# A change to a kernel

A Trainium2 kernel in raw Bass. Each change is traced through the code before it is run; then its result is given, and at the end why.

## The inputs

From the reference program:

~~~python
D_MODEL = 2048
BATCH = 1
SEQ = 256
DEPTH = 1
MEM_LEN = 256
XA_HEADS = 4
XA_HEAD_DIM = D_MODEL // XA_HEADS
MIX_WIDTH = D_MODEL
POOL_WIDTH = MIX_WIDTH // 2
POOL_WINDOWS = (2, 4, 8, 16)
POOL_GROUP = POOL_WIDTH // len(POOL_WINDOWS)
DN_HEAD_DIM = 128
DN_WIDTH = MIX_WIDTH - POOL_WIDTH
DN_HEADS = DN_WIDTH // DN_HEAD_DIM
DN_CONV = 4
DN_CHUNK = 64
IN_WIDTH = POOL_WIDTH + 4 * DN_WIDTH + 2 * DN_HEADS
D_FF = 256 * ((8 * D_MODEL // 3 + 255) // 256)
FFN_CONV = 3
EPS = 1e-6
HEAD_DIM = 128
MIX_WIDTH_2 = D_MODEL
NSA_HEADS = MIX_WIDTH_2 // 2 // HEAD_DIM
NSA_KV_GROUPS = 2
NSA_HPG = NSA_HEADS // NSA_KV_GROUPS
MOBA_HEADS = MIX_WIDTH_2 // 2 // HEAD_DIM
CMP_LEN = 32
CMP_STRIDE = 16
CMP_HIDDEN = HEAD_DIM
SEL_LEN = 64
SEL_TOPK = 16
WINDOW = 512
MOBA_BLOCK = 256
MOBA_TOPK = 3
D_FF_2 = 4 * D_MODEL
ROPE_THETA = 10000.0
NSA_Q_CHUNK = 64
MOBA_Q_CHUNK = 16
NSA_Q_W = NSA_HEADS * HEAD_DIM
NSA_KV_W = NSA_KV_GROUPS * HEAD_DIM
NSA_GATE_W = 3 * NSA_HEADS
def setup_inputs(seed=0):
    out = dict(first_inputs(seed))
    for name, value in second_inputs(seed + 1).items():
        if name != "x":
            out[name + "_2"] = value
    return out
def setup_inputs(seed=0):
    import zlib
    import numpy as np
    out = dict(_drawn_inputs(seed))
    spreads = {}
    factors = {'mix_norm_g': 3.356,
     'pool_scale': 4.976,
     'dn_norm_g': 6.804,
     'xa_norm_g': 8.0,
     'mem_norm_g': 8.0,
     'ffn_norm_g': 4.615,
     'ffn_conv_b': 8.0,
     'final_norm_g': 2.804,
     'b_ada_2': 3.421,
     'pre_norm_mix_2': 3.849,
     'post_norm_mix_2': 11.135,
     'cmp_k_pos_2': 8.0,
     'cmp_v_pos_2': 19.36,
     'pre_norm_ffn_2': 3.583,
     'post_norm_ffn_2': 12.682}
    for name, (base, spread) in spreads.items():
        noise = np.random.default_rng([zlib.crc32(name.encode()), seed]).standard_normal(out[name].shape)
        drawn = base * np.exp(spread * noise) if base else spread * noise
        out[name] = __import__('jax').numpy.asarray(drawn.astype(out[name].dtype))
    for name, factor in factors.items():
        out[name] = (out[name] * factor).astype(out[name].dtype)
    return out
~~~

## The kernel

This version passes the check below. Parts that the changes do not touch are left out, as marked.

~~~python
import numpy as np
from contextlib import ExitStack, contextmanager
import concourse.bass as bass
from concourse import mybir
F32 = mybir.dt.float32
F32R = mybir.dt.float32r
ALU = mybir.AluOpType
ACT = mybir.ActivationFunctionType
AX = mybir.AxisListType
P = 128
T = 256
NH = T // P
D = 2048
KT = D // P
# ... lines 15 to 25 left out
NSA_W = 2584
IN2_W = NSA_W + 3 * 1024
W2A = 432
UK = 4
NSLOT = 4
NRING = 4
# ... lines 32 to 108 left out
        q.unit0, q.sub0, q.ev0, q.ada0 = units, subs, evs, adas
# ... lines 110 to 114 left out
        q.sub1, q.ev1, q.ada1 = subs, evs, adas
    assert adas == 24
    return {q.name: q for q in ph}
def program(nc, A, out):
    PH = plan()
    order = list(PH.values())
    with ExitStack() as ctx:
        sems = {}
        def S(name):
            if name not in sems:
                sems[name] = ctx.enter_context(nc.semaphore(name))
            return sems[name]
        def fixed(name, shape, dt=F32):
            return ctx.enter_context(nc.sbuf_tensor(name, shape, dt))
# ... lines 129 to 136 left out
        hhi = fixed("hhi", [P, KT, T], F32R)
# ... lines 138 to 144 left out
        gains = table("gains", KT)
        post_gain = table("post_gain", KT)
        shifts = fixed("shifts", [P, 2, KT])
# ... lines 148 to 152 left out
        cvec = table("cvec")
        csig = fixed("csig", [P, KT])
# ... lines 155 to 158 left out
        fbx = [flat[:, 512 * i:512 * i + 512] for i in range(2)]
# ... lines 160 to 175 left out
        GP = ctx.enter_context(nc.psum_tensor("GP", [P, 4, 512], F32))
        TA = ctx.enter_context(nc.psum_tensor("TA", [P, 1024], F32))
        TB = ctx.enter_context(nc.psum_tensor("TB", [P, 1024], F32))
        norm_banks = [TA[:, 0:512], TA[:, 512:1024], TB[:, 0:512], GP[:, 2, :], GP[:, 3, :]]
        def C(name, lo=0, n=None):
            a, w = CAT[name]
            return cst[:, a + lo:a + (w if n is None else lo + n)]
# ... lines 183 to 248 left out
        xg = ar("xg", [P, NH, D]); fgb = ar("fgb", [P, D]); xn_f = ar("xn_f", [P, NH, D])
        fsums, fsum, fmean, froot, frs = beta, *(s16[0][:, 4 * i:4 * i + 4] for i in range(4))
        ar = Arena()
        p2 = ar("p2", [P, NH, IN2_W])
# ... lines 253 to 308 left out
        def block_end(q, it, b):
            return q.sub0 + it * q.subs + (b + 1) * 2 * q.units
# ... lines 311 to 447 left out
        def attention_dve(dve, link, nm_, us):
            ng = 0
            def mask_max(i):
# ... lines 451 to 466 left out
                nc.vector.tensor_scalar(nm[i % 2], mx[i % 2], -u["scale"], None, ALU.mult).then_inc(N(nm_, "m")[0], 1)
# ... lines 468 to 481 left out
            def lower(i):
                nonlocal ng
                for gr in us[i]["groups"]:
                    dve.wait_ge(*N(nm_, "hi", ng + 1))
                    t = slice(gr["hf"] * P, gr["hf"] * P + P)
                    a = slice(gr["kt0"], gr["kt0"] + 4)
                    nc.vector.tensor_tensor(hlo[:, a, t], v(TB, P)[:, 4 * (ng % 2):4 * (ng % 2) + 4, :],
                                            hhi[:, a, t].bitcast(F32), ALU.subtract).then_inc(N(nm_, "lo")[0], 1)
# ... lines 490 to 514 left out
        def turn_in_act(act, nm_, dst):
            for g in range(4):
                act.wait_ge(*N(nm_, "t", g + 1))
                nc.scalar.copy(dst[:, 4 * g:4 * g + 4, :], v((TA, TB)[g % 2], T)).then_inc(N(nm_, "c")[0], 1)
# ... lines 519 to 524 left out
        def turn_in2(pe, turn, nm_):
            for g, (_, _, cs) in enumerate(columns2(nm_)):
# ... lines 527 to 529 left out
                elif nm_ == "m2":
                    pe.wait_ge(*N("natt", "lo", 4))
                    pe.wait_ge(*N("natt", "c", 12))
                for f, c in enumerate(cs):
                    for h in range(NH):
                        m = turn(tp[:, f * T + h * P:f * T + h * P + P], p2[:, h, c:c + P])
                m.then_inc(N(nm_, "t")[0], 1)
        def turn_in2_act(act, nm_):
            for g, (dst, a, _) in enumerate(columns2(nm_)):
                act.wait_ge(*N(nm_, "t", g + 1))
# ... lines 540 to 548 stand in the diff
            out = {at: list(fs) for at, fs in more.items()}
            for v_, f in table.items():
                t_, at = spot(v_)
                out.setdefault(at, []).append(lambda it, t_=t_, f=f: f() if it == t_ else None)
# ... lines 553 to 616 left out
        def _(g):
# ... lines 618 to 692 left out
            for j, w in enumerate(("cmp_k_w1_2", "cmp_v_w1_2")):
# ... lines 694 to 698 left out
                else:
                    for n, (phase, its, parts) in enumerate((("w_in2a", 3, [(KV0, 2)]),
                                                             ("w_in2a", 3, [(KV0 + 512, 2), (KV0 + 1024, 2), (0, 8)]),
                                                             ("w_in2b", 1, [(QM0, 8)]), ("w_in2b", 2, [(QM0 + 1024, 8)]))):
                        for e in range(2):
                            g.wait_ge(S(f"evac{e}"), 1 + PH[phase].ev0 + its)
# ... lines 705 to 715 left out
        def _(pe):
            def turn(dst, src, n=P):
                return pe.transpose(dst, src, ident[0:n, 0:n] if n != P else ident)
            def product(q, ahi, alo, ready, mid=None, end=None, first=None, points={}):
                def iteration(it, late):
                    for b in range(q.nb):
                        pe.wait_ge(S(f"evac{b % 2}"), it * (q.nb // 2) + (q.ev0 + b // 2 + 1))
                        for u in range(q.units):
                            if b == 0:
                                pe.wait_ge(*ready(u))
                            for s in range(2):
# ... lines 727 to 729 left out
                                for k in range(2):
                                    kt = u * UK + 2 * s + k
# ... lines 732 to 738 left out
                                m.then_inc(S("mm_done"), 1)
# ... lines 740 to 747 left out
                    if q.ada:
                        pe.wait_ge(S("unit_used"), it * (2 * len(q.seq)) + 2 * (q.unit0 + len(q.seq)) + CREDIT)
                        pe.wait_ge(S("ada_read"), it + (q.ada0 + 1))
# ... lines 751 to 773 left out
            def raw_turn(s, k):
                n = 8 * s + k
                X = raws[s][0]
                if s == 0:
                    pe.wait_ge(S(f"x_in{k // 2}"), 16)
                elif s == 1:
                    pe.wait_ge(S("mem_in"), 16)
                elif s == 2:
                    pe.wait_ge(S("evac0"), 1 + PH["mix_out"].ev1)
# ... lines 783 to 793 stand in the diff
            pe.wait_ge(S("early_in"), 16)
            for k in range(4):
                raw_turn(0, k)
            def pool_mean(i):
                if i == 0:
                    pe.wait_ge(S("evac0"), 3)
                    pe.wait_ge(S("evac1"), 2)
# ... lines 801 to 818 left out
            def conv_turn(g):
                end = (1040 + 512 * (g + 1) - 1) // 428
                pe.wait_ge(S("evac0"), 2 + end // 2)
                pe.wait_ge(S("evac1"), 1 + (end + 1) // 2)
# ... lines 823 to 829 left out
            def conv_back(g):
# ... lines 831 to 835 left out
                for h in range(NH):
                    for f in range(4):
                        m = turn(TB[:, h * 512 + f * P:h * 512 + f * P + P], cbuf[g % 3][:, f, h * P:h * P + P])
                m.then_inc(S("cv_b"), 1)
            todo = {0: [lambda: pool_mean(0)], 1: [lambda: conv_turn(0)], 2: [lambda: (pool_out(0), pool_mean(1))],
                    4: [lambda: (pool_out(1), pool_mean(2))], 5: [lambda: conv_turn(1)], 6: [lambda: (pool_out(2), pool_mean(3))],
                    8: [lambda: pool_out(3)], 10: [lambda: conv_back(0)], 13: [lambda: (conv_back(1), conv_turn(2))],
# ... lines 843 to 849 stand in the diff
            def halves(hf):
                if hf:
                    return [GP[:, 2 * i:2 * i + 2, :].rearrange("p a (h b) -> p (a h) b", b=P) for i in range(2)]
                return v(TA, P), v(TB, P)
# ... lines 854 to 856 left out
            for e in range(2):
                pe.wait_ge(S(f"evac{e}"), 1 + PH["wi4"].ev1)
# ... lines 859 to 997 left out
            product(PH["xq"], hhi, hlo, lambda u: (S("norm_lo"), 16 + 2 * u + 2),
                    first=lambda: pe.wait_ge(S("norm_lo"), 24), points={unit_of(k): lambda k=k: key_turn(k) for k in range(4)})
            for e in range(2):
                pe.wait_ge(S(f"evac{e}"), 1 + PH["xq"].ev1)
            pe.wait_ge(S("ada_read"), 1 + PH["xq"].ada1)
# ... lines 1003 to 1005 left out
            product(PH["xo"], hhi, hlo, lambda u: N("xatt", "lo", 8), first=lambda: None,
                    points={unit_of(v_): lambda k=k: raw_turn(3, k) for k, v_ in enumerate((6, 7, 10, 11, 14, 15))})
# ... lines 1008 to 1016 left out
            def ffn1_end(base):
                def f(it):
                    pe.wait_ge(S("evac1"), it + base[0] + 2)
                    pe.wait_ge(S("f1_f"), it + base[1] + 1)
                    if base[1]:
                        pe.wait_ge(S("ada_read"), 1 + PH["down1a"].ada1)
                    for f_ in range(4):
                        for h in range(NH):
                            m = turn(TB[:, f_ * T + h * P:f_ * T + h * P + P], tok[1][:, h, f_ * P:f_ * P + P])
                    m.then_inc(S("f1_tu"), 1)
                return f
            ba, bb = (PH["ffn1a"].ev0, 0), (PH["ffn1b"].ev0, 6)
            rest = product(PH["ffn1a"], bhi, blo, lambda u: (S("norm_lo"), 24 + 2 * u + 2), ffn1_mid(ba), ffn1_end(ba),
                           points={(0, 0, 1): lambda: (raw_turn(3, 6), raw_turn(3, 7))})
            product(PH["down1a"], fhi, flo, lambda u: (S("f1_lo"), u + 2), first=rest)
# ... lines 1032 to 1050 stand in the diff
                    pe.wait_ge(S("rope_done"), 1)
                else:
                    pe.wait_ge(S("cmp_kt"), 1)
                for g in range(2):
                    for h in range(NH):
                        c = 1024 + 256 * j + P * g
                        m = turn(TA[:, g * T + h * P:g * T + h * P + P], p2[:, h, c:c + P])
# ... lines 1058 to 1076 left out
            product(PH["w_in2c"], hhi, hlo, lambda u: (S("norm_lo"), 40),
                    points={(0, 0): lambda: cmp_turn(0), (0, 1): lambda: cmp_first(0),
                            (0, 2): lambda: (cmp_second(0), cmp_turn(1)),
                            (1, 1): lambda: cmp_first(1), (1, 2): lambda: cmp_second(1)})
            for e in range(2):
                pe.wait_ge(S(f"evac{e}"), 1 + PH["w_in2c"].ev1)
            pe.wait_ge(S("ada_read"), 1 + PH["w_in2c"].ada1)
# ... lines 1084 to 1089 left out
            pe.wait_ge(*N("natt", "lo", 4))
# ... lines 1091 to 1096 left out
            product(PH["w_ob"], hhi, hlo, lambda u: N("matt", "lo", 4),
                    points={divmod(i + 1, 4): lambda i=i: gate_row(0, i) for i in range(4)})
            norm("pf2")
            def up2_turn(s, e):
                q = PH[f"up2{s}"]
                def f(it):
                    pe.wait_ge(S(f"evac{e}"), it + q.ev0 + 2)
                    pe.wait_ge(S(f"f2_q{e}"), it + 2 * s + 1)
                    if e and s:
                        pe.wait_ge(S("ada_read"), 1 + PH[f"down2{s - 1}"].ada1)
# ... lines 1107 to 1112 left out
            for s in range(4):
                rest = product(PH[f"up2{s}"], hhi, hlo, lambda u: N("pf2", "lo", 2 * u + 2), up2_turn(s, 0), up2_turn(s, 1))
                product(PH[f"down2{s}"], f2hi, f2lo, lambda u: (S("f2_lo"), 4 * s + u + 3), first=rest,
                        points={(1, *divmod(i + 1, 4)): lambda i=i: gate_row(1, i) for i in range(4)} if s == 3 else {})
        @block.scalar
        def _(act):
            def split_hi(q, it, j):
# ... lines 1120 to 1124 left out
                for s in range(2):
                    act.wait_ge(S("mm_done"), it * q.subs + (q.sub0 + 2 * g + s - NRING + 1) + NRING)
# ... lines 1127 to 1144 left out
            def phase(q, hooks, peel=False, last={}, ahead=True, head={}):
                i0 = order.index(q)
                nq = order[i0 + 1] if i0 + 1 < len(order) and ahead else None
                same = nq is not None and nq.width == q.width and not peel and len(nq.seq) // NSLOT >= 1
                m = q.n if same else q.n - 1
                if head:
                    body(q, 0, (q, 1), {at: hooks.get(at, []) + head.get(at, []) for at in hooks.keys() | head.keys()})
                    with loop(act, m - 1) as i:
                        body(q, i + 1, (q, i + 2), hooks)
                elif m:
                    with loop(act, m) as it:
                        body(q, it, (q, it + 1), hooks)
                if not same:
                    both = {at: hooks.get(at, []) + last.get(at, []) for at in hooks.keys() | last.keys()}
                    body(q, q.n - 1, (nq, 0) if nq is not None else None, both)
            def raw_square(s, hs=(0, 1)):
                if s == 0:
                    for k in range(4):
                        act.wait_ge(S(f"x_in{k}"), 16)
                elif s == 1:
                    act.wait_ge(S("mem_in"), 16)
                else:
                    for e in range(2):
                        act.wait_ge(S(f"evac{e}"), 1 + PH[("mix_out", "xo")[s - 2]].ev1)
                for h in hs:
                    if 2 * s + h:
                        act.wait_ge(S("norm_ss"), 2 * s + h)
                    nc.scalar.activation(square[:, :], raws[s][0][:, h, :], ACT.Square, accum_out=(ss2 if s else ssm[0])[:, h:h + 1]).then_inc(S("norm_ss"), 1)
            def raw_root(s):
                act.wait_ge(S("norm_ms"), s + 1)
                nc.scalar.activation(rt2 if s else ssm[2], ms2 if s else ssm[1], ACT.Sqrt).then_inc(S("norm_rt"), 1)
            def raw_upper(s, k):
                n = 8 * s + k
# ... lines 1178 to 1184 stand in the diff
                    def f(it):
                        e = b % 2
                        act.wait_ge(S("mm_done"), block_end(q, it, b) + NRING)
                        col = (q.nb * it + b) * q.width + base
                        if lastcol is not None and isinstance(it, int) and it == q.n - 1 and b == q.nb - 1:
                            col = lastcol
                        if scale is not None:
                            act.wait_ge(S("raw_rs"), scale + 1)
                            for h in range(NH):
                                m = nc.scalar.activation(dst[:, h, bass.ds(col, q.width)], GP[:, 2 * e + h, 0:q.width], ACT.Copy,
                                                         scale=scale_of[scale][:, h:h + 1])
                        else:
                            m = nc.scalar.copy(dst[:, :, bass.ds(col, q.width)], GP[:, 2 * e:2 * e + 2, 0:q.width])
                        m.then_inc(S(f"evac{e}"), 1)
                    return f
                return {(b + 1) * q.units + LEAD: [hook(b)] for b in range(q.nb)}
            def root_mean(nm_, X, ready, dst):
                for h in range(NH):
                    for w in ready[h]:
                        act.wait_ge(*w)
                    nc.scalar.activation(dst(h), X[:, h, :], ACT.Square, accum_out=ss[:, h:h + 1]).then_inc(N(nm_, "ss")[0], 1)
                    act.wait_ge(*N(nm_, "ms", h + 1))
                    nc.scalar.activation(rt[:, h:h + 1], ms[:, h:h + 1], ACT.Sqrt).then_inc(N(nm_, "rt")[0], 1)
            def evacuated(name):
                return [[(S("evac0"), 1 + PH[name].ev1), (S("evac1"), 1 + PH[name].ev1)], []]
            def norm(nm_, X, ready, between=None):
# ... lines 1211 to 1213 left out
                for g in range(8):
                    q, h = divmod(g, NH)
                    act.wait_ge(*N(nm_, "f", g + 1))
                    nc.scalar.copy(hhi[:, 4 * q:4 * q + 4, h * P:h * P + P], fbx[g % 2].rearrange("p (a b) -> p a b", b=P))\
                        .then_inc(N(nm_, "hi")[0], 1)
            act.wait_ge(S("tab_in"), 16)
            raw_upper(0, 0)
            raw_upper(0, 1)
            split_hi(order[0], 0, 0)
# ... lines 1223 to 1231 stand in the diff
                act.wait_ge(S("gp_ax"), 1)
                nc.scalar.activation(zc, zb, ACT.Exp, scale=-1.0)
                nc.scalar.activation(ea, ea, ACT.Exp).then_inc(S("gp_e"), 1)
            def pool_mean(i):
# ... lines 1236 to 1238 left out
                nc.scalar.copy(mixT[:, :, :], v(TB, T)[:, 0:2, :]).then_inc(S("pool_mix"), 1)
# ... lines 1240 to 1251 left out
            def conv_sigmoid(g):
# ... lines 1253 to 1255 left out
                nc.scalar.activation(csg[:, :, :], cbuf[g % 3][:, :, :], ACT.Sigmoid).then_inc(S("cv_s"), 1)
            def conv_store(g):
                act.wait_ge(S("cv_b"), g + 1)
                c = QKV + 512 * g
                nc.scalar.copy(p1[:, :, c:c + 512], v(TB, 512)).then_inc(S("cv_e"), 1)
            todo = {2: [lambda it: pool_mean(0)], 3: [lambda it: tap(0)], 4: [lambda it: (pool_out(0), pool_mean(1))],
                    6: [lambda it: (pool_out(1), pool_mean(2))], 7: [lambda it: tap(1)],
                    8: [lambda it: (pool_out(2), pool_mean(3), conv_sigmoid(0))], 10: [lambda it: pool_out(3)],
                    11: [lambda it: gate_inputs()], 12: [lambda it: (conv_store(0), conv_sigmoid(1))], 13: [lambda it: gate_exps()],
                    15: [lambda it: (conv_store(1), tap(2))], 19: [lambda it: tap(3)], 20: [lambda it: conv_sigmoid(2)],
                    22: [lambda it: conv_store(2)], 23: [lambda it: tap(4)], 24: [lambda it: conv_sigmoid(3)],
# ... lines 1267 to 1273 stand in the diff
                for at, fs in slots(todo, q.name).items():
                    hooks[at] = hooks.get(at, []) + fs
                phase(q, hooks, ahead=(k < 4))
            conv_sigmoid(5)
            conv_store(5)
            def banks(hf):
                if hf:
                    return [GP[:, 2 * i:2 * i + 2, :].rearrange("p a (h b) -> p (a h) b", b=P) for i in range(2)]
                return v(TA, P), v(TB, P)
            AB = [banks(hf) for hf in range(NH)]
            for hf in range(NH):
                act.wait_ge(S("dn_ms"), hf + 1)
                nc.scalar.activation(r16[hf], m16[hf], ACT.Sqrt).then_inc(S("dn_rt"), 1)
            hp = hhi[:, 0:8, :].rearrange("p (a f) t -> p f a t", f=2)
            for f in range(2):
                nc.scalar.copy(hp[:, f, :, :], p1[:, f, 0:1024].rearrange("p (a t) -> p a t", t=T)).then_inc(S("pool_hi"), 1)
# ... lines 1290 to 1295 left out
            for step in ((0, 1), (2,), (3,)):
                for hf in range(NH):
                    for j in step:
# ... lines 1299 to 1301 left out
                        nc.scalar.copy(DN[hf][("KT", "KBT", "QT", "QT")[j]], AB[hf][j % 2]).then_inc(S("dn_tc"), 1)
            with loop(act, 5) as lv:
                for hf in range(NH):
                    for e in range(2):
                        a = slice(4 * e, 4 * e + 4)
                        act.wait_ge(S("lv_y"), lv * 4 + (2 * hf + e + 1))
                        nc.scalar.copy(DN[hf]["YY"][:, a, :], AB[hf][0][:, a, :]).then_inc(S("lv_yc"), 1)
            for hf in range(NH):
                act.wait_ge(S("dn_uu"), hf + 1)
                nc.scalar.copy(DN[hf]["TT"], AB[hf][0]).then_inc(S("dn_uc"), 1)
                act.wait_ge(S("dn_uw"), hf + 1)
                nc.scalar.copy(DN[hf]["KBT"], AB[hf][1]).then_inc(S("dn_wc"), 1)
            for hf in range(NH):
                act.wait_ge(S("dn_uw"), hf + 1)
                nc.scalar.activation(DN[hf]["LT"], hd(hf, 3), ACT.Sigmoid).then_inc(S("dn_zs"), 1)
            def out_copy(hf):
                act.wait_ge(S("sc_o"), 2 * hf + 2)
                nc.scalar.copy(DN[hf]["MT"], AB[hf][1]).then_inc(S("dn_oc"), 1)
            def out_root(hf):
                act.wait_ge(S("dn_oms"), hf + 1)
                nc.scalar.activation(r16[hf][:, 0:8], m16[hf][:, 0:8], ACT.Sqrt).then_inc(S("dn_ort"), 1)
            def out_upper(hf):
                act.wait_ge(S("dn_yt"), hf + 1)
                nc.scalar.copy(hhi[:, 8:16, hf * P:hf * P + P], AB[0][hf]).then_inc(S("dn_hi"), 1)
# ... lines 1326 to 1341 left out
            def key_copy(k):
                for g in (2 * k, 2 * k + 1):
                    act.wait_ge(S("kx_t"), g + 1)
                    nc.scalar.copy(kTx[:, 2 * g:2 * g + 2, :], raw_bank(g).rearrange("p (a b) -> p a b", b=T)).then_inc(S("kx_c"), 1)
# ... lines 1346 to 1349 left out
            def ffn1(q, fb0):
                def evac(e):
                    def f(it):
                        act.wait_ge(S("mm_done"), block_end(q, it, e) + NRING)
# ... lines 1354 to 1356 left out
                        m.then_inc(S(f"evac{e}"), 1)
                    return f
                def gate(it):
                    act.wait_ge(S("f1_tg"), it + fb0 + 1)
                    act.wait_ge(S("f1_lo"), it + fb0 + 1)
                    for f in range(4):
                        c = 16 * (it + fb0) + 4 * f
                        m = nc.scalar.activation(ft[:, f, :], v(TA, T)[:, f, :], ACT.Identity,
                                                 scale=ffn_w[:, bass.ds(c + 2, 1)], bias=ffn_w[:, bass.ds(c + 3, 1)])
                    m.then_inc(S("f1_a"), 1)
                    act.wait_ge(S("f1_conv"), it + fb0 + 2)
                    nc.scalar.activation(fsg[:, :, :], ft[:, :, :], ACT.Sigmoid).then_inc(S("f1_s"), 1)
                def up(it):
                    act.wait_ge(S("f1_f"), it + fb0 + 2)
                    nc.scalar.copy(fhi[:, bass.ds(4 * it, 4), :], ft[:, :, :]).then_inc(S("f1_hi"), 1)
                return {q.units + LEAD: [evac(0)], 2 * q.units: [gate], 2 * q.units + LEAD: [evac(1), up]}
            phase(PH["ffn1a"], ffn1(PH["ffn1a"], 0), head={3: [lambda it: raw_square(3)],
                                                           4: [lambda it: (raw_upper(3, 6), raw_upper(3, 7), raw_root(3))]})
            phase(PH["down1a"], {})
# ... lines 1376 to 1383 stand in the diff
                                         accum_out=fsums[:, 8 * i + 4 * h + b:8 * i + 4 * h + b + 1]).then_inc(S("norm_ss"), 1)
# ... lines 1385 to 1390 stand in the diff
            nc.scalar.activation(froot, fmean, ACT.Sqrt).then_inc(S("norm_rt"), 1)
            act.wait_ge(S("raw_rs"), 5)
            def pre2_scaled(k):
# ... lines 1394 to 1406 stand in the diff
                    act.wait_ge(S(f"evac{e}"), 1 + PH["w_in2a"].ev1)
                nc.scalar.activation(gates.rearrange("p (a b) -> p a b", b=24), p2[:, :, NSA_W - 24:NSA_W], ACT.Sigmoid)\
                    .then_inc(S("gates"), 1)
            def cmp_copy(j):
# ... lines 1411 to 1413 left out
                nc.scalar.copy(kTc, v(TA, T)[:, 0:2, :]).then_inc(S("cmp_kt"), 1)
            def cmp_sigmoid(j):
                act.wait_ge(S("cmp_hb"), j + 1)
                nc.scalar.activation(hid[:, 31:61], hid[:, 0:30], ACT.Sigmoid).then_inc(S("cmp_sg"), 1)
            def cmp_out(j):
                act.wait_ge(S("cmp_o"), j + 1)
                if j == 0:
                    nc.scalar.copy(kcT, TB[:, 0:30].rearrange("p (a b) -> p a b", b=15)).then_inc(S("cmp_oc"), 1)
                else:
                    nc.scalar.copy(vc, TB[0:CMP_N, 0:256].rearrange("p (a b) -> p a b", b=P)).then_inc(S("cmp_oc"), 1)
            hooks = {3: [lambda it: (nsa_gates(), cmp_copy(0))], 4: [lambda it: cmp_sigmoid(0)],
# ... lines 1425 to 1432 left out
            def gate_copy(n, i):
                act.wait_ge(S("gate_mm"), 4 * n + i + 1)
                nc.scalar.copy(gpb[n][:, 512 * i:512 * i + 512], TA[:, 512 * (i % 2):512 * (i % 2) + 512]).then_inc(S("gpb"), 1)
            phase(PH["w_oa"], store(PH["w_oa"], o2))
            hooks = {3 + i: [lambda it, i=i: gate_copy(0, i)] for i in range(4)}
# ... lines 1438 to 1446 left out
            def up2(q, s):
                def evac(e):
                    def f(it):
                        act.wait_ge(S("mm_done"), block_end(q, it, e) + NRING)
                        nc.scalar.activation(tok2[e][:, :, :], GP[:, 2 * e:2 * e + 2, :], ACT.Relu).then_inc(S(f"evac{e}"), 1)
                    return f
                def square(e):
                    def f(it):
                        act.wait_ge(S(f"f2_t{e}"), it + 2 * s + 1)
                        act.wait_ge(S("f2_lo"), 2 * it + 4 * s + e + 1)
                        nc.scalar.activation(fq2[e][:, :, :], v((TA, TB)[e], T), ACT.Square).then_inc(S(f"f2_q{e}"), 1)
                        act.wait_ge(S(f"f2_q{e}"), it + 2 * s + 2)
                        nc.scalar.copy(f2hi[:, bass.ds(8 * it + 4 * e, 4), :], fq2[e][:, :, :]).then_inc(S("f2_hi"), 1)
# ... lines 1460 to 1467 left out
        def _(dve):
            link = Chain(dve, S("dve_step"))
            TTo = nc.vector.tensor_tensor
            def split_lo(q, it, j):
                kind, b, u = q.seq[j]
                if kind == "a":
                    dve.wait_ge(S(f"raw_in{j % NSLOT}"), 16 * (it * (len(q.seq) // NSLOT) + q.unit0 // NSLOT + j // NSLOT + 1))
                    for k in range(4):
                        kt = 4 * u + k
                        c = csig[:, kt:kt + 1]
                        if kt == 0:
                            dve.wait_ge(S("ada_sum"), it + q.ada0 + 1)
# ... lines 1480 to 1495 left out
            def body(q, it, nxt, hooks):
# ... lines 1497 to 1511 left out
                if q.ada:
                    dve.wait_ge(S("ada_sum"), it + q.ada0 + 2)
                    nc.vector.tensor_copy(mod[:, bass.ds(4 * (it + q.ada0), 4)], TB[:, 512:516]).then_inc(S("ada_read"), 1)
            def phase(q, hooks, peel=False, links=0, last={}, ahead=True, head={}):
                i0 = order.index(q)
                nq = order[i0 + 1] if i0 + 1 < len(order) and ahead else None
                same = nq is not None and nq.width == q.width and not peel
                per = links + (8 if q.ada else 0)
                m = q.n if same else q.n - 1
                if head:
                    body(q, 0, (q, 1), {at: hooks.get(at, []) + head.get(at, []) for at in hooks.keys() | head.keys()})
                    with loop(dve, m - 1) as i:
                        with link.loop(i, m - 1, per):
                            body(q, i + 1, (q, i + 2), hooks)
                elif m:
                    with loop(dve, m) as it:
                        with link.loop(it, m, per):
                            body(q, it, (q, it + 1), hooks)
                if not same:
                    both = {at: hooks.get(at, []) + last.get(at, []) for at in hooks.keys() | last.keys()}
                    body(q, q.n - 1, (nq, 0) if nq is not None else None, both)
            def raw_mean(s):
                dve.wait_ge(S("norm_ss"), 2 * s + 2)
                nc.vector.tensor_scalar(ms2 if s else ssm[1], ss2 if s else ssm[0], 1.0 / D, EPS, ALU.mult, ALU.add).then_inc(S("norm_ms"), 1)
            def raw_scale(s):
                dve.wait_ge(S("norm_rt"), s + 1)
                nc.vector.reciprocal(scale_of[s], rt2 if s else ssm[2]).then_inc(S("raw_rs"), 1)
            def raw_lower(s, k):
                n = 8 * s + k
# ... lines 1541 to 1547 stand in the diff
                return {v_: (lambda k=k: raw_lower(s, k)) for k, v_ in enumerate(spots)}
            def add_to_x(q):
                def hook(b):
                    def f(it):
                        e = b % 2
                        dve.wait_ge(S("mm_done"), block_end(q, it, b) + NRING)
                        c = bass.ds((q.nb * it + b) * 512, 512)
                        TTo(x[:, :, c], GP[:, 2 * e:2 * e + 2, :], x[:, :, c], ALU.add).then_inc(S(f"evac{e}"), 1)
                    return f
                return {(b + 1) * q.units + LEAD: [hook(b)] for b in range(q.nb)}
            def rsqrt_mean(nm_, h):
                r = slice(h, h + 1)
                dve.wait_ge(*N(nm_, "ss", h + 1))
                nc.vector.tensor_scalar(ms[:, r], ss[:, r], 1.0 / D, EPS, ALU.mult, ALU.add).then_inc(N(nm_, "ms")[0], 1)
                dve.wait_ge(*N(nm_, "rt", h + 1))
                link(nc.vector.reciprocal(rstd[:, r], rt[:, r]))
            def norm(nm_, X, gain, shift=None, between=None):
# ... lines 1565 to 1570 left out
                def low(g):
                    q, h = divmod(g, NH)
                    a, t = slice(4 * q, 4 * q + 4), slice(h * P, h * P + P)
                    dve.wait_ge(*N(nm_, "hi", g + 1))
                    TTo(hlo[:, a, t], fbx[g % 2].rearrange("p (a b) -> p a b", b=P), hhi[:, a, t].bitcast(F32),
                        ALU.subtract).then_inc(N(nm_, "lo")[0], 1)
                for g in range(8):
# ... lines 1578 to 1581 left out
                    if g >= 2:
                        dve.wait_ge(*N(nm_, "lo", g - 1))
# ... lines 1584 to 1591 left out
            for name, n in (("unit_used", CREDIT), ("mm_done", NRING), ("evac0", 1), ("evac1", 1), ("ada_sum", 1),
                            ("ada_read", 1), ("f1_lo", 1), ("f2_lo", 2), ("f1_conv", 1), ("f1_f", 1), ("f2_q0", 1), ("f2_q1", 1)):
                dve.sem_inc(S(name), n)
            dve.wait_ge(S("tab_in"), 16)
            raw_lower(0, 0)
            raw_lower(0, 1)
            split_lo(order[0], 0, 0)
# ... lines 1599 to 1608 stand in the diff
                nc.vector.scalar_tensor_tensor(zb, za, -1.0, za, ALU.mult, ALU.max).then_inc(S("gp_ax"), 1)
            def gate_second():
                dve.wait_ge(S("gp_e"), 1)
                link(nc.vector.tensor_scalar(zd, zc, 2.0, None, ALU.add))
# ... lines 1613 to 1635 left out
            def squares(hf, i):
                dve.wait_ge(S("cv_e"), 2 * i + 2)
                t3, sq = hd(hf, i), DN[0]["MT"]
                link(TTo(sq, t3, t3, ALU.mult))
                link(nc.vector.tensor_reduce(s16[hf][:, 8 * i:8 * i + 8], sq, AX.X, ALU.add))
            todo = {12: [lambda it: gate_first()], 14: [lambda it: gate_second()], 19: [lambda it: squares(0, 0)],
                    23: [lambda it: squares(1, 0)], 27: [lambda it: squares(0, 1)], 31: [lambda it: squares(1, 1)]}
# ... lines 1643 to 1651 stand in the diff
                if hf:
                    return [GP[:, 2 * i:2 * i + 2, :].rearrange("p a (h b) -> p (a h) b", b=P) for i in range(2)]
                return v(TA, P), v(TB, P)
            AB = [banks(hf) for hf in range(NH)]
            for hf in range(NH):
                nc.vector.tensor_scalar(m16[hf], s16[hf], EPS, None, ALU.add).then_inc(S("dn_ms"), 1)
            for e in range(2):
                dve.wait_ge(S(f"evac{e}"), 1 + PH["wi4"].ev1)
            for hf in range(NH):
                TTo(DN[hf]["KB"], rows(C("upto"), 8), cols(gdec[:, hf * 8:hf * 8 + 8], P), ALU.mult).then_inc(S("dn_tg"), 1)
            for hf in range(NH):
                dve.wait_ge(S("dn_diff"), hf + 1)
                TTo(DN[hf]["DT"], AB[hf][1], rows(C("chunk_mask"), 8), ALU.add).then_inc(S("dn_dm"), 1)
# ... lines 1665 to 1727 left out
            def out_squares(hf):
# ... lines 1729 to 1732 left out
                nc.vector.tensor_scalar(m16[hf][:, 0:8], s16[hf][:, 0:8], 1.0 / P, EPS, ALU.mult, ALU.add).then_inc(S("dn_oms"), 1)
# ... lines 1734 to 1750 left out
            for hf in range(NH):
                t = slice(hf * P, hf * P + P)
                dve.wait_ge(S("dn_hi"), hf + 1)
                TTo(hlo[:, 8:16, t], AB[0][hf], hhi[:, 8:16, t].bitcast(F32), ALU.subtract).then_inc(S("dn_lo"), 1)
# ... lines 1755 to 1763 left out
            def ffn1(q, fb0):
# ... lines 1765 to 1776 left out
                def up(it):
                    dve.wait_ge(S("f1_tu"), it + fb0 + 1)
                    TTo(ft[:, :, :], v(TB, T), ft[:, :, :], ALU.mult).then_inc(S("f1_f"), 1)
# ... lines 1780 to 1783 left out
            phase(PH["ffn1a"], ffn1(PH["ffn1a"], 0), links=2,
                  head={3: [lambda it: raw_mean(3)], 4: [lambda it: (raw_lower(3, 6), raw_lower(3, 7), raw_scale(3))]})
            phase(PH["down1a"], add_to_x(PH["down1a"]))
            phase(PH["ffn1b"], ffn1(PH["ffn1b"], 6), links=2)
            def modulation(j, c0, gi):
                link(TTo(shifts[:, j, :], mod[:, c0:c0 + 16], b_ada[:, c0:c0 + 16], ALU.add))
                link(TTo(mod[:, c0 + 16:c0 + 32], mod[:, c0 + 16:c0 + 32], b_ada[:, c0 + 16:c0 + 32], ALU.add))
                link(nc.vector.scalar_tensor_tensor(gains[:, gi, :], mod[:, c0 + 16:c0 + 32], 1.0, gains[:, gi, :], ALU.add, ALU.mult))
            def final_gain(b):
                if b == 0:
                    dve.wait_ge(S("fgb_in"), 16)
                dve.wait_ge(S(f"evac{b % 2}"), 2 + PH["down1b"].ev0 + b // 2)
# ... lines 1796 to 1803 stand in the diff
            link(nc.vector.tensor_reduce(fsum, fsums.rearrange("p (a b) -> p a b", b=4), AX.X, ALU.add))
            link(nc.vector.tensor_scalar(fmean[:, 0:2], fsum[:, 0:2], 1.0 / D, EPS, ALU.mult, ALU.add))
            link(nc.vector.tensor_scalar(fmean[:, 2:4], fsum[:, 2:4], 1.0 / D, None, ALU.mult))
            nc.vector.scalar_tensor_tensor(fmean[:, 2:4], fmean[:, 0:2], EPS, fmean[:, 2:4], ALU.mult, ALU.add).then_inc(S("norm_ms"), 1)
            dve.wait_ge(S("norm_rt"), 5)
            nc.vector.reciprocal(frs, froot).then_inc(S("raw_rs"), 1)
            dve.wait_ge(S("raw_rs"), 5)
            for h in range(NH):
                m = nc.vector.tensor_scalar(xn_f[:, h, 0:512], xg[:, h, 0:512], frs[:, 2 + h:3 + h], None, ALU.mult)
            m.then_inc(S("p2_x0"), 1)
            def pre2_full(g):
                dve.wait_ge(S("norm_t"), 32 + g + 1)
                if g >= 2:
# ... lines 1817 to 1837 stand in the diff
                dve.wait_ge(S("cmp_in"), 64)
                if j:
                    dve.wait_ge(S("cmp_hid"), 1)
# ... lines 1841 to 1845 left out
            def cmp_silu(j):
# ... lines 1847 to 1850 left out
                nc.vector.tensor_scalar(hid[:, 0:30], TA[:, 512:542], hid[:, 30:31], None, ALU.add).then_inc(S("cmp_hb"), 1)
# ... lines 1852 to 1875 left out
            def post(n, o, done):
                for h in range(NH):
# ... lines 1878 to 1881 left out
                    TTo(x[:, h, :], x[:, h, :], o[:, h, :], ALU.add).then_inc(S(done), 1)
# ... lines 1883 to 1893 left out
            def down2(q, s):
                def hook(b):
                    def f(it):
                        dve.wait_ge(S("mm_done"), block_end(q, it, b) + NRING)
# ... lines 1898 to 1902 left out
                        m.then_inc(S(f"evac{b}"), 1)
# ... lines 1904 to 1956 left out
~~~

## The check

Each version is built for the chip and then run in the instruction-level simulator with its race detector on. The run must end, and the outputs must be finite and agree with the reference within bounds. A version can fail by a data race, a semaphore race, a deadlock, NaN or inf, wrong values, a read of memory that it has not written, or a refusal by the build. The simulator fills memory that was never written with NaN and refuses most reads of bytes that still belong to an earlier tile. The race detector takes semaphore waits and drains, with what follows from them, as order. Queue order serves between TensorE's matmuls and transposes, except in the row-tile case below; on another engine it does not order a compute instruction's write after an earlier compute instruction's read, whatever the distance. It also counts as data races, when nothing orders them, two engines on one PSUM bank and 32-partition quadrant, reads included; two matmuls from different row tiles of one tiling mode into one bank and quadrant; and two Pool instructions in which different Q7 cores both read or both write the same 16 partitions, the cores being counted from each operand's start partition. A wait on an engine's compute instruction covers its earlier compute instructions. Most reads of SBUF or PSUM bytes last written under another tensor's name are refused, padding included.

## Change 1, to the kernel above

~~~diff
--- before.py
+++ after.py
@@ -540,9 +540,10 @@
                 m = nc.scalar.copy(dst[:, a:a + 4, :], v((TA, TB)[g % 2], T)).then_inc(N(nm_, "c")[0], 1)
         xn_of = {"pf2": None}
         raws = [(x, 0, hhi, hlo), (memt, 2, mhi, mlo), (x, 1, hhi, hlo), (x, 3, bhi, blo)]
-        pre2_bank = [TA[:, 0:512], TA[:, 512:1024], TB[:, 0:512], GP[:, 3, :]]
-        def raw_bank(n):
-            return TA[:, 512 * (n % 2):512 * (n % 2) + 512]
+        pre2_bank = [TA[:, 0:512], TA[:, 512:1024], TB[:, 0:512], GP[:, 3, :], GP[:, 2, :], TB[:, 512:1024], TA[:, 0:512], TA[:, 512:1024]]
+        def raw_bank(n, s=None):
+            t = TB if s == 0 and n % 4 >= 2 else TA
+            return t[:, 512 * (n % 2):512 * (n % 2) + 512]
         def spot(v):
             return (v // 8, v % 8 + 1) if v % 8 >= LEAD else (v // 8 - 1, v % 8 + 9)
         def hooked(table, more={}):
@@ -783,11 +784,14 @@
                     pe.wait_ge(S("evac1"), 1 + PH["mix_out"].ev1)
                 else:
                     pe.wait_ge(S(f"evac{k // 2 % 2}"), 2 + PH["xo"].ev0 + k // 4)
-                if n >= 2:
+                if s == 0:
+                    if k >= 4:
+                        pe.wait_ge(S("norm_lo"), k - 3)
+                else:
                     pe.wait_ge(S("norm_lo"), n - 1)
                 for j in range(2):
                     for h in range(NH):
-                        m = turn(raw_bank(n)[:, j * T + h * P:j * T + h * P + P], X[:, h, (2 * k + j) * P:(2 * k + j + 1) * P])
+                        m = turn(raw_bank(n, s)[:, j * T + h * P:j * T + h * P + P], X[:, h, (2 * k + j) * P:(2 * k + j + 1) * P])
                 m.then_inc(S("norm_t"), 1)
             def unit_of(v):
                 return v // 8, v % 8 // 4, v % 4
@@ -843,7 +847,7 @@
                     17: [lambda: conv_turn(3)], 20: [lambda: conv_back(2)], 21: [lambda: conv_turn(4)], 24: [lambda: conv_back(3)],
                     25: [lambda: conv_turn(5)], 28: [lambda: conv_back(4)]}
             product(PH["wi0"], hhi, hlo, lambda u: (S("norm_lo"), 2 * u + 2), first=lambda: None,
-                    points={(0, 0, u): lambda u=u: (raw_turn(0, 2 * u + 4), raw_turn(0, 2 * u + 5)) for u in range(2)})
+                    points={(0, 0, 0): lambda: [raw_turn(0, k) for k in range(4, 8)]})
             for k in range(4):
                 product(PH[f"wi{k + 1}"], hhi, hlo, lambda u: (S("norm_lo"), 8),
                         points={divmod(at - 8 * k, 4): fs[0] for at, fs in todo.items() if at // 8 == k})
@@ -1032,19 +1036,21 @@
             rest = product(PH["ffn1b"], bhi, blo, lambda u: (S("norm_lo"), 32), ffn1_mid(bb), ffn1_end(bb))
             product(PH["down1b"], fhi, flo, lambda u: (S("f1_lo"), 6 + u + 2), first=rest)
             def pre2_turn(g):
-                pe.wait_ge(*((S("p2_x"), g // 2) if g >= 2 else (S("p2_x0"), 1)))
+                pe.wait_ge(*((S("p2_x"), g // 2) if g >= 2 else (S("p2_x0"), 4)))
                 if g == 3:
                     pe.wait_ge(S("evac1"), 1 + PH["down1b"].ev1)
-                if g >= 4:
-                    pe.wait_ge(S("norm_f"), g - 3)
+                if g == 5:
+                    pe.wait_ge(S("ada_read"), PH["w_in2a"].ada0 + 1)
+                if g >= 6:
+                    pe.wait_ge(S("norm_lo"), 32 + g - 5)
                 for j in range(2):
                     for h in range(NH):
-                        m = turn(pre2_bank[g % 4][:, j * T + h * P:j * T + h * P + P], xn_f[:, h, (2 * g + j) * P:(2 * g + j + 1) * P])
+                        m = turn(pre2_bank[g][:, j * T + h * P:j * T + h * P + P], xn_f[:, h, (2 * g + j) * P:(2 * g + j + 1) * P])
                 m.then_inc(S("norm_t"), 1)
-            for g in range(4):
+            for g in range(6):
                 pre2_turn(g)
             product(PH["w_in2a"], hhi, hlo, lambda u: (S("norm_lo"), 32 + 2 * u + 2), first=lambda: None,
-                    points={(0, 0, u): lambda u=u: (pre2_turn(2 * u + 4), pre2_turn(2 * u + 5)) for u in range(2)})
+                    points={(0, 0, 0): lambda: (pre2_turn(6), pre2_turn(7))})
             product(PH["w_in2b"], hhi, hlo, lambda u: (S("norm_lo"), 40))
             def cmp_turn(j):
                 if j == 0:
@@ -1178,7 +1184,7 @@
                 act.wait_ge(S("norm_t"), n + 1)
                 _, g_, hi, _ = raws[s]
                 for j in range(2):
-                    m = nc.scalar.activation(hi[:, 2 * k + j, :], raw_bank(n)[:, j * T:j * T + T], ACT.Copy, scale=gains[:, g_, 2 * k + j:2 * k + j + 1])
+                    m = nc.scalar.activation(hi[:, 2 * k + j, :], raw_bank(n, s)[:, j * T:j * T + T], ACT.Copy, scale=gains[:, g_, 2 * k + j:2 * k + j + 1])
                 m.then_inc(S("norm_hi"), 1)
             def store(q, dst, base=0, lastcol=None, scale=None):
                 def hook(b):
@@ -1223,9 +1229,8 @@
             raw_upper(0, 2)
             raw_upper(0, 3)
             split_hi(order[0], 0, 1)
-            for k in range(4, 8):
-                raw_upper(0, k)
-            nc.scalar.activation(csig[:, :], cvec[:, :], ACT.Sigmoid).then_inc(S("csig"), 1)
+            raw_upper(0, 4)
+            raw_upper(0, 5)
             def gate_inputs():
                 nc.scalar.activation(beta.rearrange("p (a b) -> p a b", b=8), p1[:, :, BA:BA + 8], ACT.Sigmoid).then_inc(S("gp_b"), 1)
             def gate_exps():
@@ -1267,7 +1272,8 @@
                     26: [lambda it: conv_store(3)], 27: [lambda it: tap(5)], 28: [lambda it: conv_sigmoid(4)],
                     30: [lambda it: conv_store(4)]}
             phase(PH["wi0"], store(PH["wi0"], p1, scale=0),
-                  head={3: [lambda it: raw_square(0, (0,))], 4: [lambda it: raw_square(0, (1,))], 5: [lambda it: raw_root(0)]})
+                  head={3: [lambda it: (raw_upper(0, 6), raw_upper(0, 7))], 4: [lambda it: raw_square(0, (0,))], 5: [lambda it: (raw_square(0, (1,)), raw_root(0))],
+                        7: [lambda it: nc.scalar.activation(csig[:, :], cvec[:, :], ACT.Sigmoid).then_inc(S("csig"), 1)]})
             for k in range(1, 5):
                 q = PH[f"wi{k}"]
                 hooks = store(q, p1, base=428 * wi_block(q), scale=0)
@@ -1376,8 +1382,11 @@
             phase(PH["ffn1b"], ffn1(PH["ffn1b"], 6))
             def final_squares(b, i):
                 c = slice(512 * b, 512 * b + 512)
-                act.wait_ge(*((S("fin_g"), b + 1) if i else (S(f"evac{b % 2}"), 2 + PH["down1b"].ev0 + b // 2)))
+                if b < 3:
+                    act.wait_ge(*((S("fin_g"), b + 1) if i else (S(f"evac{b % 2}"), 2 + PH["down1b"].ev0 + b // 2)))
                 for h in range(NH):
+                    if b == 3:
+                        act.wait_ge(*((S("p2_x0"), h + 2) if i else (S("evac1"), 1 + PH["down1b"].ev1) if h else (S("p2_x0"), 1)))
                     if 4 * b + 2 * i + h:
                         act.wait_ge(S("norm_ss"), 8 + 4 * b + 2 * i + h)
                     nc.scalar.activation(xn_f[:, 0, 0:512], (xg if i else x)[:, h, c], ACT.Square,
@@ -1385,6 +1394,7 @@
             phase(PH["down1b"], {8: [lambda it: final_squares(0, 0)], 9: [lambda it: final_squares(0, 1)],
                                  13: [lambda it: final_squares(1, 0)], 14: [lambda it: final_squares(1, 1)],
                                  18: [lambda it: final_squares(2, 0)], 19: [lambda it: final_squares(2, 1)]})
+            nc.scalar.activation(froot[:, 0:1], C("ones", 0, 1), ACT.Sqrt)
             final_squares(3, 0)
             final_squares(3, 1)
             act.wait_ge(S("norm_ms"), 5)
@@ -1394,13 +1404,17 @@
                 for h in range(NH):
                     m = nc.scalar.activation(xn_f[:, h, 512 * k:512 * k + 512], xg[:, h, 512 * k:512 * k + 512], ACT.Copy, scale=frs[:, 2 + h:3 + h])
                 m.then_inc(S("p2_x"), 1)
-            pre2_scaled(1)
-            for g in range(8):
-                if g in (2, 4):
-                    pre2_scaled(g // 2 + 1)
+            def pre2_upper(g):
                 act.wait_ge(S("norm_f"), g + 1)
                 nc.scalar.copy(hhi[:, 2 * g:2 * g + 2, :], fbx[g % 2].rearrange("p (a b) -> p a b", b=T)).then_inc(S("norm_hi"), 1)
-            phase(PH["w_in2a"], store(PH["w_in2a"], p2, lastcol=NSA_W - W2A), head={5: [lambda it: act.wait_ge(S("fin_x"), 2)]})
+            pre2_scaled(1)
+            pre2_scaled(2)
+            for g in range(6):
+                if g == 4:
+                    pre2_scaled(3)
+                pre2_upper(g)
+            phase(PH["w_in2a"], store(PH["w_in2a"], p2, lastcol=NSA_W - W2A), head={3: [lambda it: (pre2_upper(6), pre2_upper(7))],
+                                                                                         5: [lambda it: act.wait_ge(S("fin_x"), 2)]})
             phase(PH["w_in2b"], store(PH["w_in2b"], p2, base=NSA_W))
             def nsa_gates():
                 for e in range(2):
@@ -1541,7 +1555,7 @@
                 dve.wait_ge(S("norm_hi"), n + 1)
                 _, g_, hi, lo = raws[s]
                 for j in range(2):
-                    m = nc.vector.scalar_tensor_tensor(lo[:, 2 * k + j, :], raw_bank(n)[:, j * T:j * T + T], gains[:, g_, 2 * k + j:2 * k + j + 1],
+                    m = nc.vector.scalar_tensor_tensor(lo[:, 2 * k + j, :], raw_bank(n, s)[:, j * T:j * T + T], gains[:, g_, 2 * k + j:2 * k + j + 1],
                                                        hi[:, 2 * k + j, :].bitcast(F32), ALU.mult, ALU.subtract)
                 m.then_inc(S("norm_lo"), 1)
             def lowers(s, spots):
@@ -1599,10 +1613,8 @@
             raw_lower(0, 2)
             raw_lower(0, 3)
             split_lo(order[0], 0, 1)
-            for k in range(4, 8):
-                raw_lower(0, k)
-            dve.wait_ge(S("csig"), 1)
-            link(TTo(csig[:, :], csig[:, :], cvec[:, :], ALU.mult))
+            raw_lower(0, 4)
+            raw_lower(0, 5)
             def gate_first():
                 dve.wait_ge(S("evac0"), 3)
                 link(TTo(za.rearrange("p (a b) -> p a b", b=8), p1[:, :, BA + 8:BA + 16], rows(dtb, 2), ALU.add))
@@ -1643,9 +1655,11 @@
             for g, at in enumerate((4, 8, 16, 20, 24, 28)):
                 for s in range(1, 4):
                     todo[at + s - 1] = [lambda it, g=g, s=s: conv(g, s)]
-            phase(PH["wi0"], {}, head={4: [lambda it: raw_mean(0)], 5: [lambda it: raw_scale(0)]})
+            phase(PH["wi0"], {}, head={3: [lambda it: (raw_lower(0, 6), raw_lower(0, 7))], 5: [lambda it: (raw_mean(0), raw_scale(0))]})
             for k in range(1, 5):
                 phase(PH[f"wi{k}"], slots(todo, f"wi{k}"), ahead=(k < 4))
+            dve.wait_ge(S("csig"), 1)
+            link(TTo(csig[:, :], csig[:, :], cvec[:, :], ALU.mult))
             dve.wait_ge(S("cst_in"), 16)
             dve.wait_ge(S("gp_b"), 1)
             def banks(hf):
@@ -1796,8 +1810,18 @@
                 c = slice(512 * b, 512 * b + 512)
                 TTo(xg[:, :, c], x[:, :, c], rows(fgb[:, c], NH), ALU.mult).then_inc(S("fin_g"), 1)
             hooks = add_to_x(PH["down1b"])
-            for b in range(4):
+            def last_block(it):
+                dve.wait_ge(S("mm_done"), block_end(PH["down1b"], it, 3) + NRING)
+                c = slice(1536, 2048)
+                TTo(x[:, 0, c], GP[:, 2, :], x[:, 0, c], ALU.add).then_inc(S("p2_x0"), 1)
+                TTo(x[:, 1, c], GP[:, 3, :], x[:, 1, c], ALU.add).then_inc(S("evac1"), 1)
+                dve.wait_ge(S("p2_x0"), 1)
+                TTo(xg[:, 0, c], x[:, 0, c], fgb[:, c], ALU.mult).then_inc(S("p2_x0"), 1)
+                dve.wait_ge(S("evac1"), 1 + PH["down1b"].ev1)
+                TTo(xg[:, 1, c], x[:, 1, c], fgb[:, c], ALU.mult).then_inc(S("p2_x0"), 1)
+            for b in range(3):
                 hooks[5 * b + 7] = hooks[5 * b + 7] + [lambda it, b=b: final_gain(b)]
+            hooks[22] = [last_block]
             hooks[4] = [lambda it: modulation(0, 0, 4)]
             phase(PH["down1b"], hooks)
             dve.wait_ge(S("norm_ss"), 24)
@@ -1817,21 +1841,23 @@
                     dve.wait_ge(S("norm_lo"), 32 + g - 1)
                 for j in range(2):
                     kt = 2 * g + j
-                    m = nc.vector.tensor_scalar(fbx[g % 2][:, j * T:j * T + T], pre2_bank[g % 4][:, j * T:j * T + T], gains[:, 4, kt:kt + 1],
+                    m = nc.vector.tensor_scalar(fbx[g % 2][:, j * T:j * T + T], pre2_bank[g][:, j * T:j * T + T], gains[:, 4, kt:kt + 1],
                                                 shifts[:, 0, kt:kt + 1], ALU.mult, ALU.add)
                 m.then_inc(S("norm_f"), 1)
             def pre2_lower(g):
                 dve.wait_ge(S("norm_hi"), 32 + g + 1)
                 a = slice(2 * g, 2 * g + 2)
                 TTo(hlo[:, a, :], fbx[g % 2].rearrange("p (a b) -> p a b", b=T), hhi[:, a, :].bitcast(F32), ALU.subtract).then_inc(S("norm_lo"), 1)
-            pre2_full(0)
-            for g in range(1, 8):
+            def pre2_pair(g):
                 pre2_full(g)
-                pre2_lower(g - 1)
-            pre2_lower(7)
+                pre2_full(g + 1)
+                pre2_lower(g)
+                pre2_lower(g + 1)
+            for g in (0, 2, 4):
+                pre2_pair(g)
             def final_x(h):
                 nc.vector.tensor_scalar(x[:, h, :], xg[:, h, :], frs[:, h:h + 1], None, ALU.mult).then_inc(S("fin_x"), 1)
-            phase(PH["w_in2a"], {}, head={3: [lambda it: final_x(0)], 4: [lambda it: final_x(1)]})
+            phase(PH["w_in2a"], {}, head={3: [lambda it: pre2_pair(6)], 4: [lambda it: final_x(0)], 5: [lambda it: final_x(1)]})
             phase(PH["w_in2b"], {})
             def cmp_blocks(j):
                 dve.wait_ge(S("cmp_kt"), j + 1)
~~~

### Trace

1. Hunks in order.
 - `pre2_bank` grows to eight entries: TA0, TA1, TB0, GP3, GP2, TB1, TA0, TA1. `raw_bank(n, s)` gives TA0, TA1, TB0, TB1 in rotation for s=0.
 - PE `raw_turn`: for s=0, waits on `norm_lo` only from k=4. `wi0` now issues turns 4 to 7 at point (0,0,0).
 - PE `pre2_turn`: `p2_x0` threshold 4, an `ada_read` wait at g=5, a `norm_lo` wait from g=6. Six turns come before `w_in2a`, two at (0,0,0).
 - ACT: `raw_upper` 6, 7 move to slot 3, squares and root to 4 and 5, the `csig` sigmoid to 7.
 - ACT: `final_squares` for b=3 waits per half. A dummy Sqrt writes `froot[:, 0:1]`. `pre2_upper` 6, 7 move into slot 3.
 - DVE: `raw_lower` 6, 7 at slot 3, mean and scale at 5, `csig` product after `wi4`.
 - DVE: `last_block` replaces hook 22 of `down1b`. `pre2_pair` is new; `final_x` moves to slots 4 and 5.

2. First transposes. Turns 0 to 3 write TA0, TA1, TB0, TB1 without a bank wait, all unused before. Turn 4 (TA0) waits `norm_lo` >= 1, the lower of k=0. Turn 5 waits 2, turn 6 (TB0) waits 3, turn 7 (TB1) waits 4. Each lower waits `norm_hi`, so both readers of the old contents are finished, and ACT and DVE do not read one bank together. PE writes elsewhere meanwhile. This closes by `pe.wait_ge(S("norm_lo"), k - 3)`.

3. Does TB1 collide with the adaptive sum at `TB[:, 512:516]`, or TB0 with `pool_mean`? `wi0` unit 3 of block 0 waits `norm_lo` 8, so everything PE issues after it follows all reads of TB. For s=1, n=8 waits `norm_lo` 7 and lands on TA0, which of the s=0 turns' contents was last read by lower 4 (count 5). No collision.

4. Can turns 6 and 7 inside unit 0 deadlock? They need lowers 2 and 3. DVE issues these before its phase, between `split_lo` of units 0 and 1, and their turns precede the product. Unit 1 needs `norm_lo` 4, unit 2 needs 6; lowers 4 and 5 are ahead of the phase and need only turns 4 and 5. Unit 3 needs 8, from slot 3. By the `mm_done` formula, `split_hi` of unit g needs 2g+2 counts, four of them initial: g=2 needs unit 0, g=3 needs unit 1, g=4 needs unit 2. None needs unit 3 before slot 3 is served. It makes progress.

5. ACT slot 5 holds `raw_square(0,(1,))` and `raw_root(0)`; DVE slot 5 holds `raw_mean` and `raw_scale`. Is this same-slot round trip safe? The body loops are left out. `spot` places unit v at slot v+1, and 8+v at slot 9+v for small v, and both engines key hooks alike. That indicates slot j after the split of unit j-1 on both. DVE then reaches slot 5 needing only splits and uppers that ACT issued before its own slot 5. Chain: `norm_ss` 2, `norm_ms` 1, `norm_rt` 1, `raw_rs` 1. The first scaled store, at slot 6 (4 units plus LEAD 2, LEAD read off `hooks[5*b+7]` against five units), waits `raw_rs` 1. It is satisfiable.

6. `csig`: the visible user is the `kind == "a"` branch of `split_lo`. Could `wi0` to `wi4` hold such units? The plan is left out. The `wi` points use eight units per trip, `conv_back` fills all of TB including the sum bank, and `phase(..., ahead=(k < 4))` stops `wi4` from splitting ahead. The visible phases guarded with `ada1` are `xq`, `down1a`, `w_in2c` and `down2`. Nothing printed puts an adaptive unit in `wi`. The product, now after `wi4`, waits `csig` 1 from slot 7 and then runs through `link`, before any later split. No premature use is found.

7. `last_block`. Slot 22 is 4*5+2, the old block 3 hook, and the assignment removes both the old add and the gain. `evac1` still rises once. `x[:,0]` takes GP2 and raises `p2_x0` to 1; `x[:,1]` takes GP3 and raises `evac1` to 1+ev1. Each `xg` multiply waits on its producer, which matters because the Trainium skill's Vector engine page says DRAIN does not make a same-engine read-after-write safe. `p2_x0` becomes 2, then 3. Only DVE raises it visibly, and in order.

8. ACT for b=3: `x[:,0]` after `p2_x0` 1, `x[:,1]` after `evac1`, `xg[:,0]` after 2, `xg[:,1]` after 3. The scaled first quarter of `xn_f` raises it to 4, which is what turns 0 and 1 wait for. `fin_g` now ends at 3; visible waits ask b+1 for b<3 only, so at most 3. `norm_ss` still reaches 24.

9. The dummy Sqrt: does its write race with the real `froot` write? Later `final_squares` incs on ACT are waited for through `norm_ss`, and a wait covers the engine's earlier instructions. The column is rewritten before DVE reads it. It is an SBUF fp32 activation, legal. Whether CAT has "ones" is in omitted lines. The part of `cst` read here was awaited by PE with `early_in`, and ACT has since waited on many later PE results.

10. `pre2` turns. g=2 and 3 need `p2_x` 1, g=4 and 5 need 2, g=6 and 7 need 3. ACT issues scaled 1 and 2 before any upper, and scaled 3 before upper 4, so all exist before the phase. GP3 is guarded by `evac1` at g=3; GP2 at g=4 was read by the earlier DVE add, covered by `p2_x0` 4. TB1 at g=5 waits `ada_read` ada0+1, the standing count when every earlier sum is copied. TA0 at g=6 waits `norm_lo` 33, after `pre2_full(0)`; TA1 at g=7 waits 34.

11. Does `w_in2a` block 1 overwrite GP2 or GP3 before DVE reads them, its `evac1` wait being already met? Block 0 runs first and unit 3 requires `norm_lo` 40, which follows every `pre2_full`. The adaptive sum in TB1 also follows. Closed by that ready wait.

12. `fbx` reuse in `pre2_pair(2)`: full(2) waits `norm_lo` 33, lower 0; full(3) waits 34, lower 1. Lower waits `norm_hi`, so ACT has read too. For pair 6, full(6) waits 37, full(7) waits 38, both supplied by pair 4. ACT upper 6 and 7 need `norm_f` 7 and 8, raised before DVE waits for `norm_hi`. Split 2 needs unit 0 only, which needs `norm_lo` 34, and unit 3 is served by slot 3. No cycle.

13. `final_x` at slots 4 and 5 reads `xg`; `p2` is in a new arena that may share its bytes. ACT slot 5 waits `fin_x` 2 ahead of the store at slot 6. `xn_f` reads by turns 6 and 7 precede block 0's end, on which that store waits.

14. Forecast. Nothing printed fails. The riskiest access is the reuse of GP2, GP3 and TB1 against the matmuls of `w_in2a`, closed by `norm_lo` 40 at unit 3. What stays unseen is the adaptive units in the plan, the "ones" name and the body loops. A pass is expected.

Verdict before the run: it passes the check (chance of passing: 84 in 100).

### Result

The version passed the check. It also gave the right result on a Trainium2 chip.

## Why change 1 passed

A near version failed with a data race:

~~~text
PsumBankConflict: PSUM bank conflict (core 0): Activation READ(TA) and the earlier DVE READ(TA) both use PSUM bank 4, partitions 0-31, and nothing orders them: the earlier instruction is DVE instruction #1167 and engine Activation is only synchronized with DVE instructions through #1165.
[cut]
~~~

From that version to this one:

~~~diff
--- before.py
+++ after.py
@@ -1406,14 +1406,12 @@
                 m.then_inc(S("p2_x"), 1)
             def pre2_upper(g):
-                act.wait_ge(S("norm_t"), 32 + g + 1)
-                for j in range(2):
-                    kt = 2 * g + j
-                    m = nc.scalar.activation(hhi[:, kt, :], pre2_bank[g][:, j * T:j * T + T], ACT.Identity, bias=shifts[:, 0, kt:kt + 1],
-                                             scale=gains[:, 4, kt:kt + 1])
-                m.then_inc(S("norm_hi"), 1)
-            for k in range(1, 4):
-                pre2_scaled(k)
-                pre2_upper(2 * k - 2)
-                pre2_upper(2 * k - 1)
+                act.wait_ge(S("norm_f"), g + 1)
+                nc.scalar.copy(hhi[:, 2 * g:2 * g + 2, :], fbx[g % 2].rearrange("p (a b) -> p a b", b=T)).then_inc(S("norm_hi"), 1)
+            pre2_scaled(1)
+            pre2_scaled(2)
+            for g in range(6):
+                if g == 4:
+                    pre2_scaled(3)
+                pre2_upper(g)
             phase(PH["w_in2a"], store(PH["w_in2a"], p2, lastcol=NSA_W - W2A), head={3: [lambda it: (pre2_upper(6), pre2_upper(7))],
                                                                                          5: [lambda it: act.wait_ge(S("fin_x"), 2)]})
@@ -1848,5 +1846,4 @@
                 m.then_inc(S("norm_f"), 1)
             def pre2_lower(g):
-                dve.wait_ge(S("norm_f"), g + 1)
                 dve.wait_ge(S("norm_hi"), 32 + g + 1)
                 a = slice(2 * g, 2 * g + 2)
~~~

The easiest place to break is the pair of readers of one `pre2_bank` entry. In this version `pre2_full` on DVE is the only reader. `pre2_upper` waits `act.wait_ge(S("norm_f"), g + 1)` and copies `fbx[g % 2]`, which is SBUF, so ACT never touches that bank. Reuse holds too: g=6 waits `norm_lo` 33 and g=7 waits 34, so PE refills TA only after `pre2_full(0)` and `pre2_full(1)` have read it.

In the near version `pre2_upper` waited only on `norm_t` and read `pre2_bank[g]` itself, while `pre2_full` waited on the same transposes and read the same bank. The message reports this: Activation READ(TA) against DVE READ(TA), bank 4, Activation synchronized only through #1165. The likely pair is g=0, with #1167 the second instruction of `pre2_full(0)`. The message does not name the lines.

The rule is in the message and in the Trainium skill's PSUM page: two engines on one bank and quadrant conflict, reads included, and on trn2 such reads mostly returned wrong data. The near version is not run on a chip. The dropped `norm_f` wait in `pre2_lower` is now implied, since `norm_hi` follows `norm_f` through ACT.

The trace in hindsight. The forecast was right. Steps 10 to 12 decided it: 32+6-5=33 and 32+7-5=34 guard TA, full(6) and full(7) wait 37 and 38, and unit 3 waits 40. The near version's risk was closed in words only for the first transposes, in step 2 ("ACT and DVE do not read one bank together"). For `pre2` the trace checked `norm_f` and `fbx` but never said that ACT reads no PSUM there, and step 14 ranked other banks as riskiest. Step 5 rested on the unseen body loops, step 6 on the unseen plan, step 9 on "ones" in omitted lines. The pass settles those for the build and simulator, and the chip run gave the right result.

To carry over. When two engines take their input from one freshly transposed PSUM bank, check that a semaphore orders their reads of that bank and quadrant, or that one of them reads an SBUF copy instead; a shared wait on the transposes alone leaves the two reads in conflict.
